# A change to a kernel

A Trainium2 kernel in raw Bass. Each change is traced through the code before it is run; then its result is given, and at the end why.

## The inputs

From the reference program:

~~~python
D_MODEL = 1024
BATCH = 1
SEQ = 128
DEPTH = 1
DEC_BATCH = 1
DEC_SEQ = 512
PAST_LEN = 128
GRID_W = 64
HEAD_DIM = 64
N_Q_HEADS = 8
N_KV_HEADS = 2
GQA_GROUP = N_Q_HEADS // N_KV_HEADS
D_ATTN = N_Q_HEADS * HEAD_DIM
D_KV = N_KV_HEADS * HEAD_DIM
RWKV_HEAD = 64
N_RWKV_HEADS = 8
D_RWKV = N_RWKV_HEADS * RWKV_HEAD
DECAY_LORA = 32
AAA_LORA = 32
GATE_LORA = 96
D_RWKV_IN = 3 * D_RWKV + 2 * DECAY_LORA + 2 * AAA_LORA + GATE_LORA
D_IN = D_ATTN + 2 * D_KV + D_RWKV_IN
D_MIX = D_ATTN + D_RWKV
RWKV_SPLITS = [D_RWKV, 2 * D_RWKV, 3 * D_RWKV, 3 * D_RWKV + 2 * DECAY_LORA, 3 * D_RWKV + 2 * DECAY_LORA + 2 * AAA_LORA]
N_GROUPS = 4
EXPERTS_PER_GROUP = 4
N_EXPERTS = N_GROUPS * EXPERTS_PER_GROUP
TOP_K_FINE = 2
D_EXPERT = 512
Q_BLOCK = 128
ROPE_THETA = 10000.0
NORM_EPS = 1e-6
GN_EPS = 64e-5
DECAY_SCALE = 0.6065306597
kernel_name = 'hymba_gqa_rwkv7_hmoe_diffusion_step'
~~~

The reference program's inputs, by name, type and shape:

~~~text
x_prompt: float32 [1, 128, 1024]
x_sample: float32 [1, 512, 1024]
cache_k: float32 [1, 1, 128, 2, 64]
cache_v: float32 [1, 1, 128, 2, 64]
state_rwkv: float32 [1, 1, 2, 8, 64, 64]
c: float32 [1, 1024]
c_ctx: float32 [1024]
w_mod: float32 [1, 1024, 6144]
b_mod: float32 [1, 6144]
norm1_g: float32 [1, 1024]
norm2_g: float32 [1, 1024]
w_in: float32 [1, 1024, 2528]
mu_shift: float32 [1, 2, 1760]
q_norm_g: float32 [1, 64]
k_norm_g: float32 [1, 64]
w0: float32 [1, 2, 512]
w_lora_up: float32 [1, 2, 32, 512]
a0: float32 [1, 2, 512]
a_lora_up: float32 [1, 2, 32, 512]
g_lora_up: float32 [1, 96, 512]
k_k: float32 [1, 512]
k_a: float32 [1, 512]
r_k: float32 [1, 8, 64]
ln_x_g: float32 [1, 512]
ln_x_b: float32 [1, 512]
w_out: float32 [1, 1024, 1024]
router_c: float32 [1, 1024, 4]
router_c_b: float32 [1, 4]
router_f: float32 [1, 1024, 16]
router_f_b: float32 [1, 16]
exp_gate: float32 [1, 16, 1024, 512]
exp_up: float32 [1, 16, 1024, 512]
exp_down: float32 [1, 16, 512, 1024]
~~~

## The kernel

This version passes the check below. Parts that the changes do not touch are left out, as marked.

~~~python
from contextlib import ExitStack
import numpy as np
import concourse.bass as bass
from concourse import mybir
F32 = mybir.dt.float32
I32 = mybir.dt.int32
ACT = mybir.ActivationFunctionType
ALU = mybir.AluOpType
AX = mybir.AxisListType
P = 128
D = 1024
KT = D // P
T_CTX, T_LAT = 128, 512
T = T_CTX + T_LAT
NTT = T // P
# ... lines 16 to 21 left out
D_RWKV = 512
NC4 = D_RWKV // P
# ... lines 24 to 26 left out
C = 64
NCH = T // C
DS = 0.6065306597
NG, EPG, NE = 4, 4, 16
FE = 512
QROWS = 32
CAPQ = (4, 3, 5, 2, 2, 4, 2, 2, 4, 3, 3, 3, 3, 4, 2, 2)
FIXED = (1, 0)
RANK_OF = (14, 15, 0, 8, 9, 1, 10, 11, 2, 4, 5, 6, 7, 3, 12, 13)
NR = sum(CAPQ) // 4
NOV = 12
SPARE_ROW = NE * T
# ... lines 39 to 43 left out
def _const_cols():
    at = 0
    for name, n in (("ident", P), ("sel", 2 * P), ("istack", C), ("upto", 2 * P), ("blockones", P),
                    ("spare", P), ("eye32", 32), ("eye16", 256),
# ... lines 48 to 56 left out
def const_table():
# ... lines 58 to 79 left out
    put("eye16", np.broadcast_to(np.eye(16).reshape(1, 256), (P, 256)))
# ... lines 81 to 110 left out
        self.eng, self.sem, self.n = eng, sem, 0
# ... lines 112 to 115 left out
def build(nc, x_prompt, x_sample, cache_k, cache_v, state_rwkv, c, c_ctx, w_mod, b_mod, norm1_g, norm2_g, w_in,
# ... lines 117 to 120 left out
    with ctx:
        phase_sems = []
        def sem(name):
            one = nc.alloc_semaphore(name)
            phase_sems.append(one)
            return one
        top = [0]
        arena = ctx.enter_context(nc.sbuf_tensor("arena", [P, 53000], F32))
        ps = ctx.enter_context(nc.psum_tensor("ps", [P, 8, 512], F32))
        def view(at, *shape):
            n = int(np.prod(shape))
            assert at + n <= 53000, (at, n)
            v = arena[:, at:at + n]
            if len(shape) == 1:
                return v
            names = "abcdef"[:len(shape)]
            return v.rearrange("p (%s) -> p %s" % (" ".join(names), " ".join(names)), **dict(zip(names, shape)))
# ... lines 138 to 142 left out
        def cst(name, *shape):
            a, n = _CONST[name]
            v = const[:, a:a + n]
            if len(shape) < 2:
                return v
            names = "abcdef"[:len(shape)]
            return v.rearrange("p (%s) -> p %s" % (" ".join(names), " ".join(names)), **dict(zip(names, shape)))
        ident, istack, ones, blockones = cst("ident"), cst("istack"), cst("ones"), cst("blockones")
        stricttri = cst("stricttri")
        eye32 = cst("eye32")
        mask_s = view(_CONST["bsel"][0], 2, 2, 2 * C)
        rope_c, rope_s = cst("rope_c", 4, HD), cst("rope_s", 4, HD)
        upto = cst("upto", 2, P)
        nsel, bsel, sel = cst("nsel"), cst("bsel", NTT, P), cst("sel", 2, P)
# ... lines 157 to 161 left out
        LORA_AT = top[0]
        lora_w = take(D_RWKV)
        take(D_RWKV)
        lora_a = take(D_RWKV)
        take(D_RWKV)
        glora = take(D_RWKV)
# ... lines 168 to 170 left out
        pc_all = take(2, NC4, NCH)
# ... lines 172 to 179 left out
        over_i = ctx.enter_context(nc.sbuf_tensor("over_i", [P, 1 + 2 * NOV], I32))
# ... lines 181 to 187 left out
        xg_d = nc.dram_tensor("gathered_tokens", (SPARE_ROW + P, D), F32, kind="Internal").ap()
        yg_d = nc.dram_tensor("expert_outputs", ((NR + NOV) * P, D), F32, kind="Internal").ap()
        mod_d = nc.dram_tensor("mod_scratch", (2, 4 * D), F32, kind="Internal").ap()
        MIX_SUMS_END = R + 4 * T + T + PAST + 8 * NC4 * T + 2 * NTT * D_RWKV + 24 * P + T + 120
        at = R
        xs = view(at, NTT, D); at += NTT * D
        shift1 = view(at, 2, D); gain1 = view(at + 2 * D, 2, D); at += 4 * D
        ring = view(at, 3, KT, 512); at += 3 * KT * 512
        hT = view(at, KT, T); at += KT * T
        htmp = view(at, 2, D); at += 2 * D
        raw = view(at, 2, T + 4); at += 2 * (T + 4)
        cond = view(at, 2, 2, KT); at += 4 * KT
        modrow = view(at, 2, 512); at += 1024
# ... lines 201 to 206 stand in the diff
        order1 = [(("mod", 0), 0), (("mod", 1), 1), (("mod", 2), 2), (("mod", 3), 0), (("qkv", 0), 1), (("qkv", 1), 2),
                  (("rw", 3), 0), (("rw", 0), 1), (("mod2", 0), 2), (("mod2", 1), 0), (("rw", 1), 2), (("mod2", 2), 0),
                  (("mod2", 3), 1), (("rw", 2), 0), (("mod2", 4), 1), (("mod2", 5), 2), (("mod2", 6), 1), (("mod2", 7), 2)]
        slots, turn_in_slot, held_by = {}, {}, {}
        for what, slot in order1:
            earlier = [w_ for w_ in slots if slots[w_] == slot]
            slots[what], turn_in_slot[what], held_by[what] = slot, len(earlier) + 1, earlier[-1] if earlier else None
        ORDER_MOD = (2, 3, 0, 1)
        def chunk_of(what):
# ... lines 216 to 242 left out
        g1bc = view(CB + NET * T + 2048, D)
        at = max(at, MIX_SUMS_END)
        mrow2 = view(at, 2, 512); at += 1024
        g2row = view(R + 4608, 512)
        gain_rows = cst("gain_rows")
        lora_in, gate_in = rws[:, 12, :], rws[:, 13, :]
        lw_in = view(CB + NET * T + NCH * NC4 * C, T)
        ksq = view(R + NTT * D + 640, NC4, T)
        rk40 = view(LORA_AT + 3 * D_RWKV, P)
# ... lines 252 to 255 left out
        qn = view(R + NTT * D, NTT, 640)
        sq = qn
        hss, hrs = view(R + NTT * D + 3200, NTT, 10), view(R + NTT * D + 3250, NTT, 10)
        sq_ok, hss_ok, hstd_ok, qn_ok, kc_out, tq_mm, tq_ok = (sem(n) for n in (
            "sq_ok", "hss_ok", "hstd_ok", "qn_ok", "kc_out", "tq_mm", "tq_ok"))
        assert at <= 53000, at
# ... lines 262 to 283 left out
        with nc.Block() as block:
            @block.sync
            def _(sp):
                for n, (what, slot) in enumerate(order1):
# ... lines 288 to 290 left out
                        if kind == "mod":
                            sp.wait_ge(modrow_mm, j + 1)
                        elif kind == "qkv":
                            sp.wait_ge(qkv_mm, 2 * NTT)
                        elif kind == "rw":
                            sp.wait_ge(rw_mm, 2 + 4 * ((j + 1) % 4))
                        else:
                            sp.wait_ge(mod2_mm, j + 1)
                    sp.dma_start(ring[:, slot, :, 0:w], src).then_inc(ld_ring[slot], 16)
# ... lines 300 to 305 stand in the diff
                sp.wait_ge(qn_ok, 1)
                sp.dma_start(new_cache_v[0, 0].rearrange("s h d -> s (h d)"), vv[:, 0, :]).then_inc(st_cv, 16)
                sp.dma_start(new_cache_k[0, 0].rearrange("s h d -> s (h d)"), qn[:, 0, 512:640]).then_inc(kc_out, 16)
                for g in range(2):
                    sp.wait_ge(row_ok, g + 1)
                    for cc in range(2):
                        sp.dma_start(mod_d[cc, 2048 * g:2048 * (g + 1)].rearrange("(j n) -> j n", n=512),
                                     mrow2[4 * cc:4 * cc + 4, g, :]).then_inc(st_row[g], 16)
                sp.wait_ge(st_cv, 16)
                sp.wait_ge(kc_out, 16)
            @block.gpsimd
# ... lines 317 to 322 stand in the diff
                for z in range(2):
                    pool.dma_start(lora_w[64 * z:64 * z + 32, :], w_lora_up[0, z]).then_inc(ld_small, 16)
                    pool.dma_start(lora_w[64 * z + 32:64 * z + 33, :], w0[0, z].unsqueeze(0)).then_inc(ld_small, 16)
                    for g in range(2):
                        pool.dma_start(lora_a[64 * g + 32 * z:64 * g + 32 * z + 32, :], a_lora_up[0, z]).then_inc(ld_small, 16)
                for g in range(2):
                    for cc in range(2):
                        pool.dma_start(brow2[4 * cc:4 * cc + 4, g, :], b_mod[0, 2048 * (1 + g):2048 * (2 + g)].rearrange(
                            "(j n) -> j n", n=512)).then_inc(ld_brow[g], 16)
# ... lines 332 to 429 left out
            def _(dve):
# ... lines 431 to 448 left out
                def scaled(tt):
# ... lines 450 to 452 left out
                    dve.tensor_scalar(ssq[:, one], ssq[:, one], 1.0 / D, EPS, ALU.mult, ALU.add).then_inc(var_ok, 1)
# ... lines 454 to 488 left out
                ch(dve.tensor_reduce(hss.rearrange("p a b -> p (a b)"), sq.rearrange("p a (h d) -> p (a h) d", d=HD), AX.X, ALU.add))
# ... lines 490 to 492 left out
                def turned_heads(tt):
# ... lines 494 to 497 left out
                    ch(dve.tensor_tensor(r1, qk[:, tt, :].rearrange("p (h d) -> p h d", d=HD),
                                         hrs[:, tt, :].unsqueeze(2).to_broadcast([P, 10, HD]), ALU.mult))
                    if tt == 0:
                        for g in range(2):
                            dve.tensor_tensor(q_out[:, g], r1[:, 4 * g:4 * g + 4], gq.unsqueeze(1).to_broadcast([P, 4, HD]), ALU.mult)
                        dve.tensor_tensor(xh[:, 8:10], r1[:, 8:10], gk.unsqueeze(1).to_broadcast([P, 2, HD]), ALU.mult).then_inc(qn_ok, 1)
                        dve.wait_ge(qn_ok, 1)
                        return
                    dve.tensor_tensor(xh[:, 0:8], r1[:, 0:8], gq.unsqueeze(1).to_broadcast([P, 8, HD]), ALU.mult)
                    ch(dve.tensor_tensor(xh[:, 8:10], r1[:, 8:10], gk.unsqueeze(1).to_broadcast([P, 2, HD]), ALU.mult))
                    cosb = rope_c[:, tt - 1, :].unsqueeze(1).to_broadcast([P, 10, HD])
# ... lines 509 to 512 left out
                    for k in range(4):
                        ins = dve.tensor_tensor(o4[:, :, k, :], x4[:, :, k ^ 1, :],
                                                s4[:, k, :].unsqueeze(1).to_broadcast([P, 10, 16]), ALU.mult)
# ... lines 516 to 557 left out
            def _(pe):
# ... lines 559 to 638 left out
                for n, e in enumerate(E_ORDER):
# ... lines 640 to 656 left out
                        reduce_rows(ROW_AT[n])
                    for J in MOD2_AT.get(n, ()):
                        mod2(J)
        CHM = R + 4 * T + T + PAST
        chm = view(CHM, 2, NCH, NC4, 4, C)
        at = CHM + 8 * NC4 * T
        sigT = view(at, 2, NTT, D_RWKV)
        prob_c, probT_c = view(at, 2, 4, P), view(at + 8 * P, 2, 4, P); at += 2 * NTT * D_RWKV
        probT = view(at, 2, 2, 6, P); at += 2 * 2 * 6 * P
# ... lines 666 to 673 stand in the diff
        A_, R_, B_, K_ = range(4)
        def side_of(z, j):
# ... lines 676 to 682 stand in the diff
             "wl_mm", "sigw_ok", "al_mm", "siga_ok", "kf_ok", "cs_mm", "exps_ok", "bk_ok", "a_ok", "ops_done", "st_bo"))
        (xs_mm, cmax_ok, cexp_ok, cnorm_ok, ct_mm, ct_ok, cpv_mm, s_mm, max_ok, exp_ok, inv_ok, pt_mm, pt_ok, pv_mm, ev_ok, at_ok,
         dve2) = (sem(n) for n in (
             "ctx_s_mm", "ctx_max_ok", "ctx_exp_ok", "ctx_norm_ok", "ctx_turn_mm", "ctx_turn_ok", "ctx_pv_mm", "s_mm", "max_ok",
             "exp_ok", "inv_ok", "pt_mm", "pt_ok", "pv_mm", "ev_ok", "at_ok", "dve2"))
        st_aT = [sem("st_attn0"), sem("st_attn1")]
        NLAT = NTT - 1
        PAIRS2 = [(L, j) for L in range(NLAT) for j in range(4)]
        NP2 = len(PAIRS2)
# ... lines 692 to 703 left out
        def divisors_with(i, g):
            return NP2 - 1 if (i, g) == (NP2 - 1, 1) else i - 1 if g == 0 else -1
        def divisors(i):
            return probT[:, (i + 1) % 2, 0, 5] if i + 1 < NP2 else probT[:, i % 2, 1, 5]
# ... lines 708 to 714 left out
        STEPS = NCH
        NHEAD = 2 * NC4
        def chunk_at(z, s):
            f, n = (0, N_CTX) if s < N_CTX else (N_CTX, NCH - N_CTX)
# ... lines 719 to 724 left out
        def diagonal(v):
            return v.rearrange("p (b x) -> p b x", b=2)[:, :, 0:512].rearrange("p b (i j) -> p b i j", i=16)[:, :, :, 0:16]
# ... lines 727 to 741 left out
        def solve(dve, ch, lo, hi):
            O = diagonal(Of)
            for i in range(lo, hi):
                pr = prod[:, :, 0:i, 0:i]
                column = Msf.rearrange("p (b x) -> p b x", b=2)[:, :, i:32 * i:32]
                ch(dve.tensor_tensor(pr, column.unsqueeze(2).to_broadcast([P, 2, i, i]),
                                     O[:, :, 0:i, 0:i].rearrange("p b j c -> p b c j"), ALU.mult))
                ch(dve.tensor_reduce(O[:, :, i, 0:i], pr, AX.X, ALU.add))
        MX0, MS0, OF0, PROD0 = (CB + n for n in (0, 1024, 2080, 3136))
        SOLVE_END = CB + 3648
        assert SOLVE_END <= CB + 8 * T
        Mx, Msf, Of, prod = view(MX0, 32, 32), view(MS0, 2 * 528), view(OF0, 2 * 528), view(PROD0, 2, 16, 16)
        EARLY = 11
        first_mm, first_out, ld_mask = sem("first_diag_mm"), sem("first_diag_ok"), sem("ld_mask")
        ROUND = ((0, 1, 2), (3, 4))
        PV = 6
# ... lines 758 to 775 stand in the diff
            @block.tensor
            def _(pe):
                def decay_logits(tt):
                    if tt == 0:
                        pe.wait_ge(tanh_ok, 3)
                        pe.wait_ge(ones_row, 2)
                    if tt >= 2:
                        pe.wait_ge(sigw_ok, 2 * tt - 2)
                    for z in range(2):
                        r_ = slice(64 * z, 64 * z + 33)
# ... lines 786 to 824 left out
                def running_sums(n, p):
                    c4, z = n // 2, 1 - n % 2
                    if n + p == 0:
                        pe.wait_ge(siga_ok, 2 * NC4)
                    else:
                        pe.wait_ge(exps_ok, 2 * n + p)
                    for i, tt in enumerate(ROUND[p]):
                        mm = pe.matmul(ps[:, 7, i * P:(i + 1) * P], sigT[:, z, tt, c4 * P:(c4 + 1) * P], upto[:, z], start=True, stop=True)
                    mm.then_inc(cs_mm, 1)
# ... lines 834 to 845 left out
                def ctx_scores(g):
                    if g == 0:
                        pe.wait_ge(exps_ok, 4 * NC4)
                    else:
                        pe.wait_ge(cexp_ok, 4)
                    for j in range(4):
                        mm = pe.matmul(ps[:, 7, j * P:(j + 1) * P], group(qT, g)[:, j, 0:P], group(kT, g)[:, 0:P], start=True, stop=True)
                    mm.then_inc(xs_mm, 1)
                def turn(i, g):
# ... lines 855 to 863 left out
                    if k >= 0:
                        pe.wait_ge(inv_ok, k + 1)
                        for y in range(2):
                            mm = pe.matmul(ps[64 * y:64 * y + 64, 5, P:2 * P], rinv[:, 2 * k + y:2 * k + y + 1].to_broadcast([P, HD]), ident,
# ... lines 868 to 887 left out
                    spread_norm(c4)
                decay_logits(4)
                for c4 in range(NC4):
                    rate_logits(c4)
                scores(0)
                running_sums(0, 0)
                running_sums(0, 1)
                for i in range(NP2):
                    turn(i, 0)
# ... lines 897 to 911 stand in the diff
                pe.wait_ge(pt_ok, 2 * NP2)
                for g in range(2):
                    for j in range(4):
                        mm = pe.transpose(ps[:, 4 + g, j * P:(j + 1) * P], prob_c[:, g, j], ident)
                mm.then_inc(ct_mm, 1)
                values(NP2 - 1)
                pe.wait_ge(ct_ok, 1)
                for g in range(2):
                    mm = pe.matmul(ps[64 * g:64 * g + 64, 7, :], vv[:, 0, HD * g:HD * g + HD], probT_c[:, g].rearrange("p j t -> p (j t)"),
# ... lines 921 to 923 left out
            def _(act):
# ... lines 925 to 941 left out
                def exps(n, p):
                    c4, z = n // 2, 1 - n % 2
                    act.wait_ge(cs_mm, 2 * n + p + 1)
                    if n >= 2 and p == 0:
                        act.wait_ge(ops_done, n - 1)
# ... lines 947 to 952 left out
                def ctx_exps(g):
                    act.wait_ge(cmax_ok, g + 1)
                    for j in range(4):
                        m = 32 + 4 * g + j
                        act.activation(prob_c[:, g, j], ps[:, 7, j * P:(j + 1) * P], ACT.Exp, bias=negmax[:, m:m + 1],
                                       accum_out=rsum[:, m:m + 1]).then_inc(cexp_ok, 1)
                def exponent(i, g):
# ... lines 960 to 963 left out
                    act.activation(prob[:, g], score_banks(g), ACT.Exp, bias=negmax[:, n:n + 1],
# ... lines 965 to 970 left out
                    tiles = 6 if divisors_with(i, g) >= 0 else 5
                    act.activation(probT[:, i % 2, g, 0:tiles].rearrange("p y t -> p (y t)"), whole(4, tiles * P), ACT.Copy).then_inc(pt_ok, 1)
                def attn_store(tt, n):
                    act.dma_start(attn_d.rearrange("p (a t) -> p a t", a=4)[:, :, tt * P:(tt + 1) * P], attnT[n % 2]).then_inc(st_aT[n % 2], 16)
                for tt in range(NTT):
                    values_turned(tt)
                for k in range(2 * NTT):
                    decays(k)
                for c4 in range(NC4):
                    rates(c4)
                exps(0, 0)
                exps(0, 1)
                exponent(0, 0)
                exponent(0, 1)
                key_factors(0)
                act.wait_ge(bo_ok, NC4)
                act.dma_start(bonus_d, rws[:, 8:12, :].rearrange("p a t -> p (a t)")).then_inc(st_bo, 16)
                for i in range(NP2):
                    turned(i, 0)
                    if 1 <= i < NP2 - 1:
                        exps((i + 1) // 2, (i + 1) % 2)
                    if i + 1 < NP2:
                        exponent(i + 1, 0)
                    turned(i, 1)
                    if i + 1 < NP2:
                        exponent(i + 1, 1)
                    if i in (0, 2, 4):
                        key_factors(1 + i // 2)
# ... lines 999 to 1009 stand in the diff
                attn_store(NLAT, NLAT - 1)
                act.wait_ge(cpv_mm, 1)
                act.wait_ge(st_aT[0], 32)
                act.activation(attnT[0], ps[:, 7, :].rearrange("p (j t) -> p j t", t=P), ACT.Copy).then_inc(at_ok, 1)
                act.wait_ge(at_ok, 1)
                attn_store(0, NLAT)
                act.wait_ge(st_bo, 16)
                act.wait_ge(st_aT[0], 48)
                act.wait_ge(st_aT[1], 32)
            @block.vector
            def _(dve):
# ... lines 1021 to 1034 left out
                def product(n, k):
# ... lines 1036 to 1044 left out
                    elif k == 2:
                        dve.wait_ge(exps_ok, 2 * n + 2)
                        dve.wait_ge(bk_ok, 2 * n + 1)
                        if n:
                            dve.wait_ge(ops_done, n)
# ... lines 1050 to 1054 left out
                            dve.tensor_tensor(a3[:, :, 1:C], k3[:, :, 1:C], e3[:, :, 0:C - 1], ALU.mult).then_inc(a_ok, 1)
                    elif k == 3:
                        dve.tensor_tensor(B__, B__, ei, ALU.mult)
                    elif k == 4:
                        dve.wait_ge(bk_ok, 2 * n + 2)
                        dve.tensor_tensor(K__, K__, ei, ALU.mult)
                    else:
                        dve.wait_ge(a_ok, n + 1)
                        dve.tensor_tensor(R__, R__, by_chunk(rws[:, c4, :]), ALU.mult).then_inc(ops_done, 1)
                def maximum(i, g):
# ... lines 1065 to 1070 stand in the diff
                def divided(i):
                    L, j = PAIRS2[i]
                    if j == 0 and L >= 2:
                        dve.wait_ge(st_aT[L % 2], 16 * (L // 2))
                    dve.wait_ge(pv_mm, i + 1)
                    dve.wait_ge(pt_ok, min(2 * i + 3, 2 * NP2))
                    dve.tensor_tensor(attnT[L % 2][:, j], ps[:, PV, j * P:(j + 1) * P], divisors(i), ALU.mult).then_inc(ev_ok, 1)
                weighted_keys(0)
                weighted_keys(1)
# ... lines 1080 to 1085 left out
                maximum(0, 0)
                maximum(0, 1)
                for i in range(NP2):
                    product(i // 2, 3 * (i % 2))
                    inverted(i)
                    if i >= 2:
                        divided(i - 2)
                    if i + 1 < NP2:
                        maximum(i + 1, 0)
# ... lines 1095 to 1116 stand in the diff
                nc.clear_and_free_semaphores(phase_sems)
        YACC = CHM + 8 * NC4 * T
# ... lines 1119 to 1125 stand in the diff
                if zone[0] + n <= zone[1]:
                    zone[0] += n
                    return view(zone[0] - n, *shape)
            raise AssertionError((n, zones))
        G = [place_tile(2, 2 * NC4, 2 * C) for _ in range(2)]
        KB = [place_tile(2, NC4, P) for _ in range(2)]
        UV = [place_tile(2, NHEAD, C) for _ in range(2)]
        Mxs = [Mx, view(YACC + 3 * NHEAD * C, 32, 32), Mx]
        T1, T2 = [place_tile(32, 32) for _ in range(2)], [place_tile(32, 32) for _ in range(2)]
# ... lines 1135 to 1141 left out
        pcm = place_tile(2, NC4, NCH, 2)
# ... lines 1143 to 1183 left out
        shift2, gate1, gain2 = (view(CHM + n * CHUNK, 2, D) for n in (8, NCH, NCH + 2))
        attnX, bonus2 = view(CHM + (NCH + 4) * CHUNK, NC4, T), view(CHM + (NCH + 7) * CHUNK, NC4, T)
# ... lines 1186 to 1201 left out
        with nc.Block() as block:
            @block.sync
            def _(sp):
                assert steps_until(1, 0, 2) <= 2 and steps_until(0, 0, 4) <= 4
                assert steps_until(1, 7, NCH) <= 6 and steps_until(1, 4, 7) <= 8
                for s in range(2, STEPS):
# ... lines 1208 to 1219 left out
                        elif s in (4, 5):
                            wout_piece(sp, 4 * (s - 4) + 1 + k)
                        else:
                            a4 = k if s in (6, 8) else 3
                            to, src, got = (bonus2, bonus_d, ld_bo) if s < 8 else (attnX, attn_d, ld_at)
                            sp.dma_start(to[:, a4], src[:, a4 * T:(a4 + 1) * T]).then_inc(got, 16)
                    if s == 3:
                        sp.wait_ge(so_ok, 1)
                        for z in range(2):
# ... lines 1229 to 1235 stand in the diff
                    if s >= 2:
                        pool.wait_ge(y_mm, s - 1)
                    u = UV[s % 2]
                    if s:
                        pool.wait_ge(u_zero, 2 * s)
                    for w in range(2):
                        for jh in range(2):
                            c_ = chunk_at(w ^ jh, s)
                            heads = rows(vt, c_ % 2)[:, c_ // 2].rearrange("q p j n -> q (p j) n")
# ... lines 1245 to 1255 left out
            def _(pe):
# ... lines 1257 to 1267 left out
                def inner(s):
# ... lines 1269 to 1272 left out
                    for p in range(2):
                        for j in range(NC4):
                            h = p * NC4 + j
                            for z in range(2):
                                X = (T1 if z == 0 else T2)[g % 2]
                                for b in range(2):
                                    q = at_block(z, b, j)
                                    mm = pe.matmul(ps[q:q + 32, BINNER, h * 32:(h + 1) * 32],
                                                   block32(G[s % 2], z, b, j)[:, z, h, 32 * b:32 * b + 32],
                                                   block32(X, z, b, j)[:, :, p * 16 + e * 4 + j], start=True, stop=True)
# ... lines 1283 to 1472 left out
            def _(dve):
                ch = Chain(dve, dve4)
                def turn_diag(g):
                    dve.wait_ge(m_ok, 2 * g - (0 if len(GROUPS[g]) == 4 else 1))
                    ch(dve.transpose(Msf[:, 0:1024], Mxs[g].rearrange("p c m -> p (c m)")))
                    dve.nop().then_inc(ms_ok, 1)
                def turn_back(g, half):
# ... lines 1480 to 1483 left out
                    flat = Of[:, 0:1024]
# ... lines 1485 to 1488 left out
                def masked(s, z):
                    dve.wait_ge(g_mm[z], s + 1)
                    dve.tensor_tensor(G[s % 2][:, z].rearrange("q (i y) n -> q i (y n)", y=2),
                                      ps[:, 2 * z:2 * z + 2, :].rearrange("q b (x n) -> q (b x) n", x=2),
                                      mask_s[:, z].rearrange("q y n -> q (y n)").unsqueeze(1).to_broadcast([P, NC4, 4 * C]), ALU.mult).then_inc(g_ok[z], 1)
                def z_out(s):
                    dve.wait_ge(w4_mm, s + 1)
                    dve.tensor_tensor(Zc, ps[:, BINNER, 0:256].rearrange("q (h n) -> q h n", n=32),
                                      eye32.unsqueeze(1).to_broadcast([P, NHEAD, 32]), ALU.add).then_inc(z4_ok, 1)
                def by_head(v):
                    return v.rearrange("q j (p n) -> q j p n", p=2)
                solve(dve, ch, EARLY, 13)
                masked(0, 0)
                solve(dve, ch, 13, 15)
                masked(0, 1)
                solve(dve, ch, 15, 16)
# ... lines 1505 to 1515 left out
                for s in range(STEPS):
                    more = s + 1 < STEPS
                    g, at = 1 + s // 4, s % 4
                    if s < 8:
                        if at == 0:
                            turn_diag(g)
                        solve(dve, ch, *((1, 5), (7, 11), (12, 14), (15, 16))[at])
# ... lines 1523 to 1529 left out
                    if s < 8:
                        if at < 3:
                            solve(dve, ch, *((5, 7), (11, 12), (14, 15))[at])
# ... lines 1533 to 1536 left out
                    if more:
                        z_out(s + 1)
                        for z in range(2):
                            S0, S1 = state_in(s)[:, z], state_out(s)[:, z]
                            sn = ps[:, BSN + z, :].rearrange("q (j n) -> q j n", j=NC4)
                            pc_ = pcm[:, z, :, chunk_at(z, s), :].unsqueeze(3).to_broadcast([P, NC4, 2, C])
# ... lines 1543 to 1557 left out
        rwT, yn = view(CB, NC4, T), view(CB + HALF, NCH, NC4, C)
        catT = [attnX, rwT]
        WOUT = CHM
        h2 = [view(P + D, D), view(P, D), view(CB + HALF + 2 * D, D), view(CB + HALF + D, D), view(CB + HALF, D)]
        XS = 53000 - NTT * D
        xs2 = view(XS, NTT, D)
        gate2 = view(XS - 2 * D, 2, D)
        RING, PIECE = XS - 2 * D - 9 * KT * FE, KT * FE
        h2T = view(CB + HALF + 3 * D, 2, 4, P)
        def h2T_of(tt, k4):
            return h2T[:, tt % 2] if k4 else rwT[:, :, tt * P:(tt + 1) * P]
        assert YACC + NCH * NC4 * C <= XS - 2 * D and RING >= CB + HALF
        wg = [view(RING + j * PIECE, KT, FE) for j in (1, 7, 5)]
        wu = [view(RING + j * PIECE, KT, FE) for j in (2, 3, 6)]
        wd = [view(RING + j * PIECE, 4, D) for j in (8, 4, 0)]
        assert CB + HALF + 4 * D <= RING + PIECE and CB + 2 * HALF <= RING + PIECE and RING + 3 * PIECE <= CHM
        assert CHM + 2 * KT * 512 <= RING + 6 * PIECE and CHM + (NCH + 4) * CHUNK + HALF <= RING + 8 * PIECE
# ... lines 1575 to 1586 left out
        xg = [view(P, D), view(CB + D, D)]
        SEGS = [[] for _ in range(NR)]
# ... lines 1589 to 1596 left out
        def load_rows(eng, r):
            for n, c0, q0, nq in SEGS[r]:
                if n < len(FIXED):
                    src = xg_d[FIXED[n] * T + QROWS * q0:FIXED[n] * T + QROWS * (q0 + nq), :]
                else:
                    src = xg_d[bass.ds(row_at(eng, n) + QROWS * q0, QROWS * nq), :]
# ... lines 1603 to 1605 left out
        lv = [LORA_AT]
        def small_view(*shape):
            v = view(lv[0], *shape)
            lv[0] += int(np.prod(shape))
            assert lv[0] <= LORA_AT + 4 * D_RWKV
            return v
        gmean, gvar = small_view(NCH * NC4), small_view(NCH * NC4)
# ... lines 1613 to 1624 left out
        plan_f, over_f = small_view(2, NE), small_view(1 + 2 * NOV)
# ... lines 1626 to 1639 left out
        with nc.Block() as block:
            @block.sync
            def _(sp):
# ... lines 1643 to 1646 left out
                for a, i in enumerate((2, 1)):
                    for cc in range(2):
                        sp.dma_start(mod_cols[:, a, cc, :], mod_d[cc, D * i:D * (i + 1)].rearrange("(k p) -> p k", p=P),
                                     allow_slow_non_contiguous=True).then_inc(ld_cols, 16)
                for i, dst, done in ((2, gain2, ld_m2), (1, shift2, ld_m2), (3, gate2, ld_g2b)):
                    for cc in range(2):
                        sp.dma_start(dst[:, cc, :], mod_d[cc, D * i:D * (i + 1)].partition_broadcast(P)).then_inc(done, 16)
# ... lines 1654 to 1663 left out
            def _(pool):
                for b, (t0, t1) in enumerate(BATCHES):
                    pool.wait_ge(slot_ok, b + 1)
                    for tt in range(t0, t1):
                        for r in range(2):
                            pool.indirect_dma_start(
                                out=xg_d, out_offset=bass.IndirectOffsetOnAxis(ap=slot_i[:, r * NTT + tt:r * NTT + tt + 1], axis=0),
# ... lines 1671 to 1838 left out
            def _(dve):
                ch = Chain(dve, dve5)
                def bc(v, n):
                    return v.unsqueeze(2).to_broadcast([P, v.shape[1], n])
                def tile_of(v, tt):
                    return v[:, 2 * tt:2 * tt + 2].rearrange("p a b c -> p (a b) c")
                def centre(tt):
                    ya, gm = tile_of(yacc, tt), gmean[:, 8 * tt:8 * tt + 8]
                    ch(dve.tensor_reduce(gm, ya, AX.X, ALU.add))
                    ch(dve.tensor_scalar(gm, gm, 1.0 / C, None, ALU.mult))
                    dve.tensor_tensor(ya, ya, bc(gm, C), ALU.subtract).then_inc(gm_ok, 1)
                def spread(tt):
                    gv = gvar[:, 8 * tt:8 * tt + 8]
                    dve.wait_ge(gsq_ok, tt + 1)
                    ch(dve.tensor_reduce(gv, tile_of(yn, tt), AX.X, ALU.add))
# ... lines 1854 to 1871 left out
                def routing_weights():
                    dve.wait_ge(ld_cols, 64)
                    for cc in range(2):
                        ins = dve.tensor_tensor(shift_w[:, cc], router, mod_cols[:, 1, cc].unsqueeze(2).to_broadcast([P, KT, NG + NE]), ALU.mult)
                    ins.then_inc(rw_ok, 1)
                    for cc in range(2):
                        ins = dve.tensor_tensor(route_w[:, cc], router, mod_cols[:, 0, cc].unsqueeze(2).to_broadcast([P, KT, NG + NE]), ALU.mult)
                    ins.then_inc(rw_ok, 1)
                def base_row():
                    dve.wait_ge(base_mm, 1)
                    both = ps[:, 1, 160:160 + 2 * KT * (NG + NE)].rearrange("p (c k n) -> p c n k", c=2, k=KT)
                    for cc in range(2):
                        ins = dve.tensor_reduce(base[:, cc], both[:, cc], AX.X, ALU.add)
                    ch(ins)
                    ch(dve.tensor_tensor(base, base, rbias.unsqueeze(1).to_broadcast([P, 2, NG + NE]), ALU.add))
# ... lines 1887 to 1899 left out
                def scale_of(tt):
# ... lines 1901 to 1905 left out
                    dve.tensor_scalar(ssq[:, tt:tt + 1], ssq[:, tt:tt + 1], 1.0 / D, EPS, ALU.mult, ALU.add).then_inc(v2_ok, 1)
# ... lines 1907 to 1915 left out
                def first_max(hot, eq, vals, mx, m2):
                    n = vals.shape[1]
                    ch(dve.tensor_reduce(mx, vals, AX.X, ALU.max))
                    ch(dve.tensor_tensor(eq, vals, bc(mx, 4), ALU.is_equal))
                    ch(dve.tensor_tensor(eq, eq, cst("prio").unsqueeze(1).to_broadcast([P, n, 4]), ALU.mult))
                    ch(dve.tensor_reduce(m2, eq, AX.X, ALU.max))
                    ch(dve.tensor_tensor(hot, eq, bc(m2, 4), ALU.is_equal))
                def choose(b, t0, t1):
# ... lines 1924 to 1933 left out
                    picked = ghot[:, ts].unsqueeze(3).to_broadcast([P, n, NG, EPG])
                    ch(dve.tensor_tensor(prod[:, ts].rearrange("p t (g e) -> p t g e", g=NG), by_group, picked, ALU.mult))
                    ch(dve.tensor_reduce(lsel[:, ts], prod[:, ts].rearrange("p t (g e) -> p t e g", g=NG), AX.X, ALU.add))
# ... lines 1937 to 1940 left out
                    for r, hot in ((0, hot1), (1, hot2)):
                        ins = dve.tensor_tensor(E12[:, r, ts].rearrange("p t (g e) -> p t g e", g=NG),
                                                hot[:, ts].unsqueeze(2).to_broadcast([P, n, NG, EPG]), picked, ALU.mult)
                    ch(ins)
                    dve.tensor_tensor(Msum[:, ts], E12[:, 0, ts], E12[:, 1, ts], ALU.add).then_inc(m_ok, 1)
                def place_rows(b, t0, t1):
# ... lines 1947 to 1952 left out
                    ch(dve.tensor_tensor(prod2[:, :, ts], E12[:, :, ts], posn[:, ts].unsqueeze(1).to_broadcast([P, 2, n, NE]), ALU.mult))
                    ch(dve.tensor_reduce(slot_f[:, :, ts], prod2[:, :, ts], AX.X, ALU.add))
# ... lines 1955 to 1984 left out
                ch(dve.tensor_copy(offs[:, 0], cst("expert_row")))
# ... lines 1986 to 2003 left out
                ch(dve.tensor_tensor(cnt, offs[:, NTT], cst("expert_row"), ALU.subtract))
                ch(dve.scalar_tensor_tensor(key, cnt, 16.0, cst("tie"), ALU.mult, ALU.add))
                ch(dve.tensor_tensor(sq, key.unsqueeze(1).to_broadcast([P, NE, NE]), key.unsqueeze(2).to_broadcast([P, NE, NE]), ALU.is_gt))
                ch(dve.tensor_reduce(rank, sq, AX.X, ALU.add))
                ch(dve.tensor_tensor(sq, rank.unsqueeze(1).to_broadcast([P, NE, NE]),
                                     cst("rank_of").unsqueeze(2).to_broadcast([P, NE, NE]), ALU.is_equal))
                ch(dve.tensor_tensor(sq, sq, cst("tile_iota").unsqueeze(1).to_broadcast([P, NE, NE]), ALU.mult))
                ch(dve.tensor_reduce(plan_f[:, 0], sq, AX.X, ALU.add))
                ch(dve.tensor_scalar(plan_f[:, 1], plan_f[:, 0], float(T), None, ALU.mult))
                dve.tensor_copy(plan_i[:, :], plan_f.rearrange("p a n -> p (a n)")).then_inc(table_ok, 1)
        yo, hid, xgT, sg, hidT = view(CB, D), view(CB + 2 * D, FE), view(P + D, KT, P), view(P + 2 * D, FE), view(LORA_AT + 4 * D_RWKV, 4, P)
        assert CB + 2 * D + FE <= RING and P + 2 * D + FE <= _CONST["prio"][0] and lv[0] <= LORA_AT + 4 * D_RWKV
# ... lines 2016 to 2029 left out
        def n_over(eng):
            return eng.value_load(over_i[0:1, 0:1], min_val=0, max_val=NOV)
        with nc.Block() as block:
            @block.sync
            def _(sp):
# ... lines 2035 to 2054 left out
                with sp.If(more > 0):
# ... lines 2056 to 2059 left out
                    with sp.Fori(0, NOV) as j:
# ... lines 2061 to 2069 left out
            def _(pe):
# ... lines 2071 to 2108 left out
                for r in range(1, NR):
                    gate_up(r)
                    if r + 1 < NR:
# ... lines 2112 to 2114 left out
                down(NR - 1)
                pe.wait_ge(over_ok, 1)
                more = n_over(pe)
                with pe.If(more > 0):
                    for one in (o_gm, o_um, o_ym):
                        pe.nop().then_inc(one, 1)
                    pe.wait_ge(yo_a, NR)
                    pe.wait_ge(yo_v, NR)
                    with pe.Fori(0, NOV) as j:
# ... lines 2124 to 2149 left out
            def _(act):
# ... lines 2151 to 2159 left out
                def y_out(r):
# ... lines 2161 to 2166 left out
                    act.dma_start(yg_d[r * P:(r + 1) * P, :], yo).then_inc(y_st, 16)
# ... lines 2168 to 2173 left out
                for r in range(1, NR):
                    sigmoid(r)
                    if r + 1 < NR:
                        x_out(r + 1)
                    if r + 3 < NR:
# ... lines 2179 to 2181 left out
                y_out(NR - 1)
                act.wait_ge(y_st, 16 * NR)
                act.wait_ge(over_ok, 1)
                more = n_over(act)
                with act.If(more > 0):
                    with act.Fori(0, NOV) as j:
                        with act.If(j < more):
                            row = act.value_load(over_i[0:1, bass.ds(j + 1 + NOV, 1)], min_val=0, max_val=SPARE_ROW)
                            act.dma_start(xg[0], xg_d[bass.ds(row, P), :]).then_inc(o_rows, 16)
# ... lines 2191 to 2200 left out
                            act.dma_start(yg_d[bass.ds(j * P + NR * P, P), :], yo).then_inc(o_st, 16)
# ... lines 2202 to 2204 left out
            def _(dve):
                ch = Chain(dve, dve6)
                def wide(v, n):
                    return v.unsqueeze(1).to_broadcast([P, n, v.shape[1]])
                def tall(v, n):
                    return v.unsqueeze(2).to_broadcast([P, v.shape[1], n])
                def lookup(dst, by_expert):
                    ch(dve.tensor_tensor(prod2.rearrange("p r t e -> p (r t) e"), E12.rearrange("p r t e -> p (r t) e"),
                                         wide(by_expert, 2 * NTT), ALU.mult))
                    ch(dve.tensor_reduce(dst.rearrange("p r t -> p (r t)"), prod2.rearrange("p r t e -> p (r t) e"), AX.X, ALU.add))
                def overflow_table():
                    iota = cst("tile_iota")
                    ch(dve.tensor_tensor(sq, tall(rank, NE), wide(iota, NE), ALU.is_equal))
                    ch(dve.tensor_tensor(sq, sq, wide(cst("cap_rows"), NE), ALU.mult))
                    ch(dve.tensor_reduce(capE, sq, AX.X, ALU.add))
                    ch(dve.tensor_tensor(sq, tall(rank, NE), wide(iota, NE), ALU.is_equal))
                    ch(dve.tensor_tensor(sq, sq, wide(cst("out_row"), NE), ALU.mult))
                    ch(dve.tensor_reduce(outE, sq, AX.X, ALU.add))
# ... lines 2223 to 2228 left out
                    hot = sq[:, 0:NOV, :]
                    ch(dve.tensor_tensor(hot, wide(incl, NOV), tall(iota[:, 0:NOV], NE), ALU.is_gt))
                    return hot
                def overflow_rows(hot):
                    iota = cst("tile_iota")
                    late = sq2[:, 0:NOV, :]
                    ch(dve.tensor_tensor(late, wide(ovpos, NOV), tall(iota[:, 0:NOV], NE), ALU.is_le))
                    ch(dve.tensor_tensor(hot, hot, late, ALU.mult))
                    ch(dve.tensor_tensor(late, hot, wide(iota, NOV), ALU.mult))
                    ch(dve.tensor_reduce(over_f[:, 1:1 + NOV], late, AX.X, ALU.add))
                    ch(dve.scalar_tensor_tensor(ovsum, ovpos, -float(P), capE, ALU.mult, ALU.add))
                    ch(dve.tensor_tensor(ovsum, ovsum, cst("expert_row"), ALU.add))
                    ch(dve.tensor_tensor(late, hot, wide(ovsum, NOV), ALU.mult))
                    ch(dve.tensor_reduce(over_f[:, 1 + NOV:], late, AX.X, ALU.add))
                    ch(dve.scalar_tensor_tensor(over_f[:, 1 + NOV:], iota[:, 0:NOV], float(P), over_f[:, 1 + NOV:], ALU.mult, ALU.add))
                    ch(dve.tensor_scalar(over_f[:, 1 + NOV:], over_f[:, 1 + NOV:], float(SPARE_ROW), None, ALU.min))
                    ch(dve.tensor_copy(over_f[:, 0:1], incl[:, NE - 1:NE]))
                    dve.tensor_copy(over_i[:, :], over_f).then_inc(over_ok, 1)
                def result_rows():
                    ch(dve.tensor_tensor(outE, outE, cst("expert_row"), ALU.subtract))
                    ch(dve.tensor_tensor(capE, capE, cst("expert_row"), ALU.add))
                    ch(dve.scalar_tensor_tensor(ovsum, ovpos, float(P), capE, ALU.mult, ALU.subtract))
                    ch(dve.tensor_scalar(ovsum, ovsum, float(NR * P), None, ALU.add))
# ... lines 2252 to 2260 left out
                def weigh(t0, t1):
                    ts = slice(t0, t1)
                    ch(dve.tensor_reduce(gsum[:, ts], expc[:, ts], AX.X, ALU.add))
# ... lines 2264 to 2280 left out
                for r in range(1, NR):
# ... lines 2282 to 2288 left out
                y_out(NR - 1)
                dve.wait_ge(over_ok, 1)
                more = n_over(dve)
                with dve.If(more > 0):
                    with dve.Fori(0, NOV) as j:
# ... lines 2294 to 2301 left out
        yA, yB = view(CB, NTT, D), view(CB + NTT * D, NTT, D)
        got, y7, st7, dve7 = [sem(f"gathered_{tt}") for tt in range(NTT)], sem("y7"), sem("st7"), sem("dve7")
        first7 = sem("first7")
        with nc.Block() as block:
            @block.gpsimd
            def _(pool):
                for tt in range(NTT):
                    for r, dst in enumerate((yA, yB)):
                        pool.indirect_dma_start(
                            out=dst[:, tt, :], out_offset=None, in_=yg_d,
# ... lines 2312 to 2338 left out
_OUTS = [((1, T_CTX, D), 'float32'), ((1, T_LAT, D), 'float32'), ((1, 1, T_CTX, NKV, HD), 'float32'),
# ... lines 2340 to 2357 left out
~~~

## The check

Each version is built for the chip and then run in the instruction-level simulator with its race detector on. The run must end, and the outputs must be finite and agree with the reference within bounds. A version can fail by a data race, a semaphore race, a deadlock, NaN or inf, wrong values, a read of memory that it has not written, or a refusal by the build. The simulator fills memory that was never written with NaN and refuses most reads of bytes that still belong to an earlier tile. The race detector takes semaphore waits and drains, with what follows from them, as order. Queue order serves between TensorE's matmuls and transposes, except in the row-tile case below; on another engine it does not order a compute instruction's write after an earlier compute instruction's read, whatever the distance. It also counts as data races, when nothing orders them, two engines on one PSUM bank and 32-partition quadrant, reads included; two matmuls from different row tiles of one tiling mode into one bank and quadrant; and two Pool instructions in which different Q7 cores both read or both write the same 16 partitions, the cores being counted from each operand's start partition. A wait on an engine's compute instruction covers its earlier compute instructions. Most reads of SBUF or PSUM bytes last written under another tensor's name are refused, padding included.

## Change 1, to the kernel above

~~~diff
--- before.py
+++ after.py
@@ -201,6 +201,13 @@
         brow2 = view(at, 2, 512); at += 1024
         junk = htmp
         kcache = view(at, P); at += P
+        ztile = view(LORA_AT + D_RWKV, 512)
+        z_set, z_done = sem("ztile_set"), nc.alloc_semaphore("zero_done")
+        ZERO_BEHIND = {6: range(0, 7), 7: (7,), 8: (8,), 9: (9,), 10: (10,)}
+        ZERO_LATE = range(11, NE)
+        def zero_region(sp, e):
+            sp.dma_start(xg_d[e * T:(e + 1) * T, :].rearrange("(p b) (h n) -> p (b h) n", p=P, n=512),
+                         ztile.unsqueeze(1).to_broadcast([P, 2 * NTT, 512])).then_inc(z_done, 16)
         MOD1, NMOD2, NRW = 4, 8, 4
         E_ORDER = [12, 13] + list(range(12))
         MOD2_AT = {3: (0,), 5: (1,), 7: (2,), 9: (3,), 10: (4,), 11: (5,), 12: (6, 7)}
@@ -300,6 +307,10 @@
                     for tt in TOKENS_AFTER.get(n, ()):
                         src_x = x_prompt[0] if tt == 0 else x_sample[0, (tt - 1) * P:tt * P, :]
                         sp.dma_start(xs[:, tt, :], src_x).then_inc(ld_x[tt], 16)
+                    if n == 6:
+                        sp.wait_ge(z_set, 1)
+                    for e in ZERO_BEHIND.get(n, ()):
+                        zero_region(sp, e)
                     if n == 5:
                         sp.dma_start(const[:, EARLY_CONST:], consts[:, EARLY_CONST:NCONST]).then_inc(ld_const2, 16)
                 sp.wait_ge(kv_ok, NTT)
@@ -317,6 +328,7 @@
             def _(pool):
                 pool.memset(cond32, 0.0).then_inc(cond_zero, 1)
                 pool.memset(raw, 0.0).then_inc(raw_zero, 1)
+                pool.memset(ztile, 0.0).then_inc(z_set, 1)
                 pool.wait_ge(h_ok, 1)
                 for dst, src in small:
                     pool.dma_start(dst, src, allow_slow_non_contiguous=True).then_inc(ld_small, 16)
@@ -666,8 +678,7 @@
         t_ei = [view(at, T), lw_in]; at += T
         t_rk = [t_ei[0], probT.rearrange("p a g y t -> p (a g y t)")[:, 0:T]]
         negmax, rsum, rinv = view(at, 40), view(at + 40, 40), view(at + 80, 40); at += 120
-        zrow = view(53000 - D, D)
-        assert at <= 53000 - D, at
+        assert at <= 53000, at
         vt = view(CB + NET * T, NTT, 2, NC4, C)
         attnT = [view(_CONST["rope_c"][0], 4, P), rws[:, 12, 0:4 * P].rearrange("p (j t) -> p j t", t=P)]
         prob = view(LORA_AT, 2, 640)
@@ -676,7 +687,6 @@
             return z ^ (j % 2)
         def place_of(z, k, j):
             return 5 - k if side_of(z, j) and k >= B_ else k
-        z_set, z_done = sem("zrow_set"), nc.alloc_semaphore("zero_done")
         (rk_ok, vt_mm, vt_ok, bo_mm, bo_ok, kkb_mm, kk_ok, wl_mm, sigw_ok,
          al_mm, siga_ok, kf_ok, cs_mm, exps_ok, bk_ok, a_ok, ops_done, st_bo) = (sem(n) for n in (
              "rk_ok", "vt_mm", "vt_ok", "bo_mm", "bo_ok", "kkb_mm", "kk_ok",
@@ -758,18 +768,16 @@
         with nc.Block() as block:
             @block.sync
             def _(sp):
-                sp.wait_ge(z_set, 1)
-                for e in range(NE):
-                    sp.dma_start(xg_d[e * T:(e + 1) * T, :].rearrange("(b p) n -> p b n", p=P),
-                                 zrow.unsqueeze(1).to_broadcast([P, NTT, D])).then_inc(z_done, 16)
-                sp.dma_start(xg_d[SPARE_ROW:, :], zrow).then_inc(z_done, 16)
-                sp.dma_start(yg_d[NR * P:, :].rearrange("(b p) n -> p b n", p=P),
-                             zrow.unsqueeze(1).to_broadcast([P, NOV, D])).then_inc(z_done, 16)
+                for e in ZERO_LATE:
+                    zero_region(sp, e)
+                sp.dma_start(xg_d[SPARE_ROW:, :].rearrange("p (h n) -> p h n", n=512), ztile.unsqueeze(1).to_broadcast([P, 2, 512])).then_inc(z_done, 16)
+                sp.dma_start(yg_d[NR * P:, :].rearrange("(p b) (h n) -> p (b h) n", p=P, n=512),
+                             ztile.unsqueeze(1).to_broadcast([P, 2 * NOV, 512])).then_inc(z_done, 16)
+                sp.wait_ge(z_done, 16 * (NE + 2))
             @block.gpsimd
             def _(pool):
                 for u in range(2):
                     pool.wait_ge(st_row[u], 32)
-                pool.memset(zrow, 0.0).then_inc(z_set, 1)
                 pool.wait_ge(kkb_mm, NC4)
                 pool.dma_start(mask_s.rearrange("p z a n -> p (z a n)"), consts[:, NCONST:]).then_inc(ld_mask, 16)
                 pool.wait_ge(ld_mask, 16)
@@ -897,15 +905,15 @@
                     if i + 1 < NP2:
                         scores(i + 1)
                     turn(i, 1)
-                    if i < NP2 - 2:
-                        running_sums(1 + i // 2, i % 2)
-                    else:
-                        ctx_scores(i - (NP2 - 2))
                     if i == NP2 - 1:
                         pe.wait_ge(ops_done, 2 * NC4)
                         pe.wait_ge(exp_ok, 2 * NP2)
                         for n in range(4):
                             diag_blocks(pe, n, (n - n % 2, n - n % 2 + 1), n % 2).then_inc(first_mm, 1)
+                    if i < NP2 - 2:
+                        running_sums(1 + i // 2, i % 2)
+                    else:
+                        ctx_scores(i - (NP2 - 2))
                     if i:
                         values(i - 1)
                 pe.wait_ge(cnorm_ok, 1)
@@ -999,11 +1007,12 @@
                     if i in (5, 9, 13):
                         act.wait_ge(ev_ok, i - 1)
                         attn_store(i // 4, i // 4 - 1)
-                    if i >= NP2 - 2:
-                        ctx_exps(i - (NP2 - 2))
+                    if i == NP2 - 2:
+                        ctx_exps(0)
                 for n in range(0, 4, 2):
                     act.wait_ge(first_mm, n + 2)
                     diag_out(act, Mx, slice(n, n + 2), n).then_inc(first_out, 1)
+                ctx_exps(1)
                 act.wait_ge(ct_mm, 1)
                 act.activation(probT_c.rearrange("p g j t -> p g (j t)"), ps[:, 4:6, :], ACT.Copy).then_inc(ct_ok, 1)
                 act.wait_ge(ev_ok, NP2)
@@ -1065,6 +1074,10 @@
                     n = 2 * i + g
                     dve.wait_ge(s_mm, n + 1)
                     dve.tensor_reduce(negmax[:, n:n + 1], score_banks(g), AX.X, ALU.max, negate=True).then_inc(max_ok, 1)
+                def ctx_maximum(g):
+                    dve.wait_ge(xs_mm, g + 1)
+                    dve.tensor_reduce(negmax[:, 32 + 4 * g:36 + 4 * g], ps[:, 7, :].rearrange("p (j t) -> p j t", t=P), AX.X, ALU.max,
+                                      negate=True).then_inc(cmax_ok, 1)
                 def inverted(i):
                     dve.wait_ge(exp_ok, 2 * i + 2)
                     dve.reciprocal(rinv[:, 2 * i:2 * i + 2], rsum[:, 2 * i:2 * i + 2]).then_inc(inv_ok, 1)
@@ -1095,22 +1108,22 @@
                         maximum(i + 1, 1)
                     product(i // 2, 3 * (i % 2) + 1)
                     product(i // 2, 3 * (i % 2) + 2)
-                    if i >= NP2 - 2:
-                        g = i - (NP2 - 2)
-                        m4 = negmax[:, 32 + 4 * g:36 + 4 * g]
-                        dve.wait_ge(xs_mm, g + 1)
-                        dve.tensor_reduce(m4, ps[:, 7, :].rearrange("p (j t) -> p j t", t=P), AX.X, ALU.max, negate=True).then_inc(cmax_ok, 1)
-                divided(NP2 - 2)
+                    if i == NP2 - 2:
+                        ctx_maximum(0)
+                ch(dve.memset(Of, 0.0))
+                ch(dve.tensor_copy(diagonal(Of), cst("eye16", 16, 16).unsqueeze(1).to_broadcast([P, 2, 16, 16])))
+                ctx_maximum(1)
+                dve.wait_ge(first_out, 2)
+                ch(dve.transpose(Msf[:, 0:1024], Mx.rearrange("p c m -> p (c m)")))
+                solve(dve, ch, 1, 5)
                 dve.wait_ge(cexp_ok, 8)
                 ch(dve.reciprocal(rinv[:, 32:40], rsum[:, 32:40]))
                 dve.tensor_tensor(prob_c.rearrange("p g j t -> p (g j) t"), prob_c.rearrange("p g j t -> p (g j) t"),
                                   rinv[:, 32:40].unsqueeze(2).to_broadcast([P, 8, P]), ALU.mult).then_inc(cnorm_ok, 1)
-                ch(dve.memset(Of, 0.0))
-                ch(dve.tensor_copy(diagonal(Of), cst("eye16", 16, 16).unsqueeze(1).to_broadcast([P, 2, 16, 16])))
+                divided(NP2 - 2)
+                solve(dve, ch, 5, 8)
                 divided(NP2 - 1)
-                dve.wait_ge(first_out, 2)
-                ch(dve.transpose(Msf[:, 0:1024], Mx.rearrange("p c m -> p (c m)")))
-                solve(dve, ch, 1, EARLY)
+                solve(dve, ch, 8, EARLY)
         with nc.Block() as block:
             @block.gpsimd
             def _(pool):
@@ -1119,7 +1132,7 @@
         yacc = view(YACC, NCH, NC4, C)
         ytok = view(YACC, NTT, NHEAD, C)
         zones = [[SOLVE_END, CB + 13 * T], [CB + NET * T + NCH * NC4 * C, R], [R, CHM],
-                 [YACC + NCH * NC4 * C, 53000 - D], [LORA_AT, LORA_AT + 4 * D_RWKV]]
+                 [YACC + NCH * NC4 * C, 53000], [LORA_AT, LORA_AT + 4 * D_RWKV]]
         def place_tile(*shape):
             n = int(np.prod(shape))
             for zone in zones:
@@ -1229,7 +1242,6 @@
                             for p in range(2):
                                 sp.dma_start(new_state[0, 0, z].rearrange("(j p) v k -> p v j k", p=2)[p], rows(stage_out[:, z], p)).then_inc(st_state, 16)
                 sp.wait_ge(st_state, 64)
-                sp.wait_ge(z_done, 16 * (NE + 2))
             @block.gpsimd
             def _(pool):
                 for s in range(STEPS):
~~~

### Trace

1. The diff, hunk by hunk.
 - Setup: adds `ztile = view(LORA_AT + D_RWKV, 512)`, moves `z_set` and `z_done` up, adds `ZERO_BEHIND`, `ZERO_LATE` and `zero_region`.
 - Block 1 sync: waits `z_set`, then issues zero DMAs into `xg_d`.
 - Block 1 Pool: memset of `ztile`, `z_set` +1.
 - Layout: `zrow` goes, the limit becomes 53000, and the old semaphore line goes.
 - Block 2 sync: five regions, the spare rows, the `yg_d` tail, then a wait for `z_done`. The Pool memset of `zrow` goes.
 - PE: `diag_blocks` moves before `ctx_scores(1)` (bank 7).
 - ACT: `ctx_exps(1)` moves behind `diag_out`.
 - DVE: `ctx_maximum` helper; `Of` memset, transpose and `solve` are reordered with `divided(14)` and `divided(15)`.
 - Zones: the fourth zone ends at 53000.
 - Block 3 sync: the `z_done` wait goes.

2. Shapes of the new DMAs. A region is 640 rows of 1024. `"(p b) (h n) -> p (b h) n"` gives b = 5 and h = 2, so the destination is [128, 10, 512] with steps 5120, 512, 1. The source is [128, 512] broadcast to [128, 10, 512]. The spare rows are [128, 2, 512]. The `yg_d` tail has 12 * 128 rows, so b = 12 and the shape is [128, 24, 512]. The sources repeat elements, which the Trainium skill's DMA page allows for a source; each destination element is named once. With 8 partitions per engine the descriptors number about 80 to 192, far below 65,535.

3. Counts of `z_done`. `ZERO_BEHIND` gives 7 regions at n = 6 and one each at n = 7, 8, 9, 10, which is 11 (experts 0 to 10). `ZERO_LATE` is 11 to 15, which is 5. With the two tails the total is 18 increments of 16, equal to `16 * (NE + 2)`. The wait at the end of block 2's sync body is met only when all have landed, so the missing block 3 wait is covered before the later scatter into `xg_d`. `z_done` comes from `nc.alloc_semaphore`, so it is not in `phase_sems` and the clear does not touch it.

4. First write of `ztile`. Pool does `pool.memset(ztile, 0.0).then_inc(z_set, 1)` and sync does `sp.wait_ge(z_set, 1)` at n = 6 before the first `zero_region`. The memset precedes `pool.wait_ge(h_ok, 1)`, so sync cannot be caught in a cycle with that wait. Closed.

5. Who else uses those columns? The allocations are `LORA_AT = top[0]`, `lora_w = take(D_RWKV)`, an unnamed `take(D_RWKV)`, `lora_a = take(D_RWKV)`, another unnamed one, then `glora`. Relative to `LORA_AT`: `lora_w` is 0 to 511, the gap 512 to 1023, `lora_a` 1024 to 1535. `ztile` fills the first gap, 512 to 1023. `rk40` starts at 1536, clear of it. The Pool loads of `lora_w` and `lora_a` name their own columns. In block 1 the printed lines show no clash.

6. Does block 2 use the gap? The unchanged line `prob = view(LORA_AT, 2, 640)` covers 0 to 1279. `prob[:, 0]` is 0 to 639 and shares 512 to 639 with `ztile`. `prob[:, 1]` is 640 to 1279 and shares 640 to 1023. So every one of the 512 columns of `ztile` is a column of `prob`. ACT writes them in `act.activation(prob[:, g], score_banks(g), ACT.Exp, ...)`.

7. Are those writes ordered after the DMAs' reads of `ztile`? Block 2's sync stream starts with `for e in ZERO_LATE: zero_region(sp, e)`, five transfers of 640 * 1024 * 4 = 2.6 MB, then 0.5 MB and 6.3 MB. At about 358 to 436 GB/s, 20 MB takes roughly 45 to 55 microseconds, and block 1's regions may still be queued in front.
 ACT's order is `values_turned`, `decays`, `rates`, `exps(0, 0)`, `exps(0, 1)`, then `exponent(0, 0)` and `exponent(0, 1)`. Their inputs come through `s_mm` and `max_ok` from PE and DVE. Sync raises nothing in block 2 but `z_done`, and the only printed wait on it is `sp.wait_ge(z_done, 16 * (NE + 2))` on sync, the last line of its body. Thus no chain from DMA completion to ACT's `prob` writes is printed. ACT repeats the write for i = 0, a middle i = 7 and i = 15, all within block 2.

8. Could the block boundary or a hidden line provide the order? The late DMAs are issued in the same block as the exponentials, so a boundary before block 2 cannot order them. Four lines of `exponent` (960 to 963) are left out; the diff does not alter them. In the version before, the source was `zrow` at 53000 - D, disjoint from `prob`, so no `z_done` wait was needed there, and the printed consumer of `z_done` sat in block 3. An unseen wait is not assumed. The write-after-read pair is open: a data race. Its effect would also be exponentials stored in place of zeros.

9. Remaining places: PE at i = 15. `diag_blocks` waits `ops_done` 8 and `exp_ok` 32. Both come from work before it: `product` ends with i = 15 on DVE, and `exponent(15, 1)` is issued by ACT at i = 14. Then `ctx_scores(1)` waits `cexp_ok` 4, from `ctx_exps(0)`, which needs `cmax_ok` 1 from `ctx_maximum(0)` at i = 14. No cycle.

10. ACT and DVE tail. ACT waits `first_mm` 2 and 4, raised ahead of `ctx_scores(1)`, then `ctx_exps(1)` waits `cmax_ok` 2. DVE's `ctx_maximum(1)` waits `xs_mm` 2 and precedes `dve.wait_ge(first_out, 2)`, so ACT and DVE do not block each other. `cexp_ok` 8 then releases the `cnorm_ok` producer, before PE's `cnorm_ok` wait. `divided(14)` needs `pv_mm` 15 from `values(14)`, ahead of that PE wait; the interior waits of `values` are left out.

11. Does the earlier `Of` memset hit live operands? `Of` is CB + 2080 to CB + 3136. It formerly followed `divided(14)` and `cexp_ok` 8; now it follows `ctx_maximum(0)`. The tensors held at CB are in left-out lines, so this stays undecided and carries no weight.

12. Space: `zrow` was 1024 columns at 53000 - 1024. The new limit of 53000 frees 4 KiB, so `at` still fits and the zone only grows.

13. Weighing. Counts, shapes and the tail's waits hold. The overlap of `ztile` and `prob` in block 2 is fixed by addresses and unordered on every schedule under a detector that, for these two instructions, counts only semaphore waits and drains, with what follows from them. The forecast is a data race between the late zero DMAs reading `ztile` and ACT writing `prob`, met before any output comparison.

Verdict before the run: it fails with a data race (chance of passing: 5 in 100).

### Result

The version failed with a data race.

~~~text
RaceCondition: Single-core race (core 0)
WRITE(arena) without proper synchronization with prior op READ(arena) that updates zero_done to 256, but this WRITE only waited on zero_done >= 176. The prior op is SDMA packets on HWDGE queue of SP (qSPDynamicHW) engines 0,1,2,3,4,5,6,7,8,9,10,11,12,13,14,15 (#45 on engine 0).
Prior Instruction I-1262 :  SP DMACopy out=[dt.float32@gathered_tokens_set+9830400:[[512, 1280], [1, 1], [1, 512]]] in=[dt.float32@arena_set+3511:[[53000, 128], [0, 10], [1, 512]]] queue=qSPDynamicHW mode=Copy oob_is_err=True cce_op=AluOpType.bypass single_packet=False ant_dge_precooked=False  update:S[zero_done]+=16
Current Instruction I-2183 : ACT Activation wait:S[max_ok]>=1 out=[dt.float32@arena_set+2999:[[53000, 128], [1, 640]], dt.float32@arena_set+51737:[[53000, 128], [1, 1]]] in=[dt.float32@ps_set:[[4096, 128], [1, 640]], dt.float32@arena_set+51697:[[53000, 128], [1, 1]], 1, 0] func=ActivationFunctionType.Exp  update:S[exp_ok]++1
~~~

## Trying a fix

Steps 6 to 8 found it: the read at 3511 is `ztile`, offset 9830400 is expert 15, and ACT writes `prob` at 2999 with 176 of 256 counted. Late sources need disjoint columns; those `zrow` left suffice without delaying ACT. `Of` likewise overwrites `rws` reads, likely, without `ops_done`.

~~~diff
--- before.py
+++ after.py
@@ -206,7 +206,7 @@
         ZERO_BEHIND = {6: range(0, 7), 7: (7,), 8: (8,), 9: (9,), 10: (10,)}
         ZERO_LATE = range(11, NE)
-        def zero_region(sp, e):
+        def zero_region(sp, e, tile=ztile):
             sp.dma_start(xg_d[e * T:(e + 1) * T, :].rearrange("(p b) (h n) -> p (b h) n", p=P, n=512),
-                         ztile.unsqueeze(1).to_broadcast([P, 2 * NTT, 512])).then_inc(z_done, 16)
+                         tile.unsqueeze(1).to_broadcast([P, 2 * NTT, 512])).then_inc(z_done, 16)
         MOD1, NMOD2, NRW = 4, 8, 4
         E_ORDER = [12, 13] + list(range(12))
@@ -679,5 +679,6 @@
         t_rk = [t_ei[0], probT.rearrange("p a g y t -> p (a g y t)")[:, 0:T]]
         negmax, rsum, rinv = view(at, 40), view(at + 40, 40), view(at + 80, 40); at += 120
-        assert at <= 53000, at
+        zlate = view(53000 - 512, 512)
+        assert at <= 53000 - 512, at
         vt = view(CB + NET * T, NTT, 2, NC4, C)
         attnT = [view(_CONST["rope_c"][0], 4, P), rws[:, 12, 0:4 * P].rearrange("p (j t) -> p j t", t=P)]
@@ -769,9 +770,10 @@
             @block.sync
             def _(sp):
+                sp.wait_ge(z_set, 2)
                 for e in ZERO_LATE:
-                    zero_region(sp, e)
-                sp.dma_start(xg_d[SPARE_ROW:, :].rearrange("p (h n) -> p h n", n=512), ztile.unsqueeze(1).to_broadcast([P, 2, 512])).then_inc(z_done, 16)
+                    zero_region(sp, e, zlate)
+                sp.dma_start(xg_d[SPARE_ROW:, :].rearrange("p (h n) -> p h n", n=512), zlate.unsqueeze(1).to_broadcast([P, 2, 512])).then_inc(z_done, 16)
                 sp.dma_start(yg_d[NR * P:, :].rearrange("(p b) (h n) -> p (b h) n", p=P, n=512),
-                             ztile.unsqueeze(1).to_broadcast([P, 2 * NOV, 512])).then_inc(z_done, 16)
+                             zlate.unsqueeze(1).to_broadcast([P, 2 * NOV, 512])).then_inc(z_done, 16)
                 sp.wait_ge(z_done, 16 * (NE + 2))
             @block.gpsimd
@@ -779,4 +781,5 @@
                 for u in range(2):
                     pool.wait_ge(st_row[u], 32)
+                pool.memset(zlate, 0.0).then_inc(z_set, 1)
                 pool.wait_ge(kkb_mm, NC4)
                 pool.dma_start(mask_s.rearrange("p z a n -> p (z a n)"), consts[:, NCONST:]).then_inc(ld_mask, 16)
@@ -1111,4 +1114,5 @@
                     if i == NP2 - 2:
                         ctx_maximum(0)
+                dve.wait_ge(ops_done, 2 * NC4)
                 ch(dve.memset(Of, 0.0))
                 ch(dve.tensor_copy(diagonal(Of), cst("eye16", 16, 16).unsqueeze(1).to_broadcast([P, 2, 16, 16])))
~~~

Block 2 now reads zeros only from `zlate`, the last 512 columns, above the layout's end and written after both `st_row` waits. The eleven earlier reads are already inside the 176 that ACT's write had counted. `z_set` reaches 2 and `z_done` still 288. The `ops_done` wait orders `Of` behind `product(7, 5)`. Left-out block 1 users of the gap, later tile placement in the longer zone and the moved diagonal work remain risks, so success is likely but not certain. Chance of passing: 77 in 100.

The patched version passed the check.

The run confirms that the message's pair is gone; the patched version was not run on a chip. Separate columns cure the fault, though "need" is too strong: an ACT wait for all of `z_done` would order it too. In block 2 half of the freed 1024 columns goes back, while the fourth zone keeps its end at 53000, and the late DMAs now wait for Pool's memset of `zlate`. The `ops_done` hunk rests on a guess about where `rws` lies and was not tested alone. The early reads still have no printed wait on `z_done` of their own.

## Why change 1 failed

The rule comes from the message: a write by a compute instruction needs a wait covering the earlier read by SP's DMA. In the kernel before the change the disjoint `zrow = view(53000 - D, D)` protected these lines. The early reads of `ztile` are covered by the count of 176 in the message.

The failing version can harm a chip too: the Trainium skill's page "DMA: Bandwidth & Descriptors" gives the full completion count as the sign that a DMA is done, and ACT does not wait for the late ones, so exponentials can land in rows meant to be zero.

The trace in hindsight. The trace's forecast was right. Steps 6 to 8 decided it: the shared columns, then the missing `z_done` wait on ACT. The message settles the doubt of step 8 about the left-out lines of `exponent`: whatever they hold, ACT's order was short of the late DMAs.

Step 2 is false in "about 80 to 192": at 8 partitions per engine the spare-row DMA has 8 * 2 = 16; the range is 16 to 192. The doubt of step 11 rested on left-out lines. The message does not settle it, and neither does the patched version, which passed with an added wait there.

To carry over. When a DMA source is moved to other columns, list every view over those columns in each block where the DMA may be in flight, and find a wait, or a chain of waits, that puts the DMA's completion before each overwrite. Where later DMAs raise the same semaphore, check that the waited count cannot be filled by them.
